# A change to a kernel

A Trainium2 kernel in raw Bass. Each change is traced through the code before it is run; then its result is given, and at the end why.

## The inputs

From the reference program:

~~~python
D_MODEL = 1024
BATCH = 1
SEQ = 1024
DEPTH = 1
DEC_BATCH = 8
DEC_SEQ = 8
PAST_LEN = 4096
PAGE_SIZE = 128
HEAD_DIM = 64
DILATED_GROUPS = ((128, 1), (512, 4), (2048, 16))
N_GROUPS = 3
H_A = 4
H_B = 4
D_A = N_GROUPS * H_A * HEAD_DIM
D_A_OUT = H_A * HEAD_DIM
D_B = H_B * HEAD_DIM
D_FF = 2816
CONV_W = 3
ROPE_THETA = 10000.0
EPS = 1e-6
Q_BLOCK = 128
SB_BIAS_INIT = -8.0
D_IN = 3 * D_A + 3 * D_B + 2 * D_MODEL
SPLITS = (D_A, 2 * D_A, 3 * D_A, 3 * D_A + D_B, 3 * D_A + 2 * D_B, 3 * D_A + 3 * D_B)
kernel_name = "hybrid_dilated_stickbreak_decoder_step"
_drawn_inputs = setup_inputs
def setup_inputs(seed: int = 0) -> dict:
    key = jax.random.key(seed)
    ks = jax.random.split(key, 24)
    f32 = jnp.float32
    def nrm(k, shape, scale):
        return jax.random.normal(k, shape, f32) * scale
    n_pages = PAST_LEN // PAGE_SIZE
    n_used = DEC_BATCH * n_pages
    n_pool = n_used + max(1, n_used // 4)
    perm = jax.random.permutation(ks[0], n_pool)
    page_table = perm[:n_used].reshape(DEC_BATCH, n_pages).astype(jnp.int32)
    win = [min(w, PAST_LEN) for (w, _) in DILATED_GROUPS]
    return {
        "x_prompt": nrm(ks[1], (BATCH, SEQ, D_MODEL), 1.0),
        "x_sample": nrm(ks[2], (DEC_BATCH, DEC_SEQ, D_MODEL), 1.0),
        "cache_kva1": nrm(ks[3], (DEPTH, DEC_BATCH, win[0], 2, H_A, HEAD_DIM), 1.0),
        "cache_kva2": nrm(ks[4], (DEPTH, DEC_BATCH, win[1], 2, H_A, HEAD_DIM), 1.0),
        "cache_kva3": nrm(ks[5], (DEPTH, DEC_BATCH, win[2], 2, H_A, HEAD_DIM), 1.0),
        "cache_kvb": nrm(ks[6], (DEPTH, n_pool, PAGE_SIZE, 2, H_B, HEAD_DIM), 1.0),
        "cache_conv": nrm(ks[7], (DEPTH, DEC_BATCH, CONV_W - 1, 2 * D_FF), 1.0),
        "page_table": page_table,
        "norm1_g": 1.0 + nrm(ks[8], (DEPTH, D_MODEL), 0.02),
        "w_in": nrm(ks[9], (DEPTH, D_MODEL, D_IN), D_MODEL ** -0.5),
        "b_gate": nrm(ks[10], (DEPTH, 2 * D_MODEL), 0.02),
        "w_proj_a": nrm(ks[11], (DEPTH, D_A_OUT, D_MODEL), D_A_OUT ** -0.5),
        "w_proj_b": nrm(ks[12], (DEPTH, D_B, D_MODEL), D_B ** -0.5),
        "w_o": nrm(ks[13], (DEPTH, D_MODEL, D_MODEL), D_MODEL ** -0.5),
        "norm2_g": 1.0 + nrm(ks[14], (DEPTH, D_MODEL), 0.02),
        "w_up": nrm(ks[15], (DEPTH, D_MODEL, 2 * D_FF), D_MODEL ** -0.5),
        "conv_w": nrm(ks[16], (DEPTH, CONV_W, 2 * D_FF), CONV_W ** -0.5),
        "conv_b": nrm(ks[17], (DEPTH, 2 * D_FF), 0.02),
        "w_down": nrm(ks[18], (DEPTH, D_FF, D_MODEL), D_FF ** -0.5),
        "sb_bias": SB_BIAS_INIT + nrm(ks[20], (DEPTH, H_B), 0.1),
        "norm_f_g": 1.0 + nrm(ks[19], (D_MODEL,), 0.02),
    }
def setup_inputs(seed=0):
    import zlib
    import numpy as np
    out = dict(_drawn_inputs(seed))
    spreads = {}
    factors = {'cache_kvb': 25.984,
     'norm1_g': 2.986,
     'b_gate': 8.0,
     'w_proj_b': 26.384,
     'norm2_g': 2.781,
     'conv_b': 3.682,
     'sb_bias': 64.0,
     'norm_f_g': 8.059}
    for name, (base, spread) in spreads.items():
        noise = np.random.default_rng([zlib.crc32(name.encode()), seed]).standard_normal(out[name].shape)
        drawn = base * np.exp(spread * noise) if base else spread * noise
        out[name] = __import__('jax').numpy.asarray(drawn.astype(out[name].dtype))
    for name, factor in factors.items():
        out[name] = (out[name] * factor).astype(out[name].dtype)
    return out
~~~

## The kernel

This version passes the check below. Parts that the changes do not touch are left out, as marked.

~~~python
from contextlib import ExitStack, contextmanager
import concourse.bass as bass
import numpy as np
from concourse import mybir
F32 = mybir.dt.float32
F32R = mybir.dt.float32r
I32 = mybir.dt.int32
ALU = mybir.AluOpType
ACT = mybir.ActivationFunctionType
AX = mybir.AxisListType
ds = bass.ds
P = 128
# ... lines 13 to 15 left out
QT = SEQ // P
NB = 8
NS = 8
# ... lines 19 to 22 left out
PAST = 4096
PAGE = 128
PAGES = PAST // PAGE
# ... lines 26 to 51 left out
def shape_constants():
# ... lines 53 to 82 left out
    after = (same & (group[:, None] > group[None, :])).astype(np.float32)
    fold = (column[:, None] == np.arange(4 * NS)[None, :]).astype(np.float32)
    c = np.ascontiguousarray
    return {
# ... lines 87 to 90 left out
        "maskp": mask.reshape(P, 3 * P), "maskd": dec, "after": after, "every": same.astype(np.float32), "fold": fold,
# ... lines 92 to 95 left out
    def sb(self, name, shape, dt=F32):
        return self.ctx.enter_context(self.nc.sbuf_tensor(f"{self.stage}_{name}", shape, dt))
# ... lines 98 to 109 left out
def front_stage(nc, K, a, o, hT_hi, hT_lo, zs, gs, copied):
    with stage(nc, "fr") as s:
# ... lines 112 to 261 left out
        def _(dve):
# ... lines 263 to 300 left out
            def rotate(p, t):
                n, half, i = rows_of(t), HD // 2, (p - PLAIN) * RT + t
                z = heads(zbank[t % 3], n)
                cos = cos_t[0:n, t * HD:(t + 1) * HD].unsqueeze(1).to_broadcast([n, WCH // HD, HD])
                sin = sin_t[0:n, t * HD:(t + 1) * HD].unsqueeze(1).to_broadcast([n, WCH // HD, HD])
# ... lines 306 to 433 left out
def prompt_dilated_stage(nc, K, a, o, zs, ls, oTd):
    with stage(nc, "pd") as s:
# ... lines 436 to 440 left out
        H, N = len(UNITS), 2 * len(UNITS)
        near = [[t - 1, t] if (g == 0 and t) or (g == 1 and t % 2) else [t] for g, t in UNITS]
        at = [2 * P * sum(len(k) for k in near[:u]) for u in range(H + 1)]
        pr = s.sb("pr", [P, 2, at[H]])
        pT = s.sb("pT", [P, 3, 512])
        oT = s.sb("oT", [P, 2, SEQ])
        mx, nm, den, lden, lse, share = (s.sb(n, [P, 2, 3, QT, 2]) for n in ("mx", "nm", "den", "lden", "lse", "share"))
        every = s.sb("every", [P, 2, 3, QT, 3, 2])
        top, total, least = s.sb("top", [P, 3 * QT, 2]), s.sb("total", [P, 3 * QT, 2]), s.sb("least", [P, 3 * QT, 2])
        sbank, tbank, obank = s.psum("sbank", 2048), s.psum("tbank", 1024), s.psum("obank", 1024)
# ... lines 451 to 454 left out
        lden_done, lse_done, chain, tops_done, powers_done, share_done = (s.sem(n) for n in (
            "lden_done", "lse_done", "chain", "tops_done", "powers_done", "share_done"))
        ls_stored, every_in = [s.sem(f"ls_stored{i}") for i in range(2)], [s.sem(f"every_in{i}") for i in range(2)]
        v_done, o_done, o_stored, copied = (s.sem(n) for n in ("v_done", "o_done", "o_stored", "copied"))
# ... lines 459 to 477 left out
        def _(sp):
# ... lines 479 to 492 left out
            for hp in range(2):
                sp.wait_ge(o_done, 2 * hp + 2)
# ... lines 495 to 504 left out
        def _(act):
# ... lines 506 to 512 left out
            def exps(n):
# ... lines 514 to 517 left out
                for h in range(2):
                    x = pr[:, hp, at[u] + h * wide:at[u] + h * wide + wide]
                    act.activation(x, x, ACT.Exp, bias=nm[:, hp, g, t, h:h + 1], scale=SCALE,
                                   accum_out=den[:, hp, g, t, h:h + 1]).then_inc(exp_done, 1)
                if t == QT - 1:
                    act.wait_ge(exp_done, 2 * n + 2)
                    act.activation(lden[:, hp, g, :, :], den[:, hp, g, :, :], ACT.Ln).then_inc(lden_done, 1)
# ... lines 525 to 527 left out
            def move_probs(n):
                if n >= 3:
                    act.wait_ge(v_done, n - 2)
                wide = at[n % H + 1] - at[n % H]
# ... lines 532 to 544 left out
        def _(dve):
            dve.wait_ge(mask_in, 16)
            def scores(n):
# ... lines 548 to 552 left out
                for h in range(2):
                    bank = (n % 2 * 2 + h) * 512
                    dve.tensor_tensor_reduce(
                        out=pr[:, hp, at[u] + h * wide:at[u] + h * wide + wide], in0=sbank[:, bank:bank + wide],
# ... lines 557 to 563 left out
            def shares(hp):
# ... lines 565 to 571 left out
                dve.tensor_tensor(x, x, top[:, :, :].unsqueeze(2).to_broadcast([P, 3 * QT, 3, 2]), ALU.subtract).then_inc(tops_done, 1)
# ... lines 573 to 577 left out
                dve.tensor_tensor(total[:, :, :], total[:, :, :], den[:, hp].rearrange("p g t h -> p (g t) h"), ALU.mult).then_inc(chain, 1)
# ... lines 579 to 581 left out
                for g in range(3):
                    dve.tensor_tensor(share[:, hp, g, :, :], every[:, hp, g, :, g, :], least[:, g * QT:g * QT + QT, :],
                                      ALU.mult).then_inc(share_done, 1)
                dve.wait_ge(share_done, 3 * hp + 3)
            def scale(n):
# ... lines 587 to 589 left out
                for h in range(2):
                    x = pr[:, hp, at[u] + h * wide:at[u] + h * wide + wide]
                    dve.tensor_scalar(x, x, share[:, hp, g, t, h:h + 1], None, ALU.mult).then_inc(scaled, 1)
            def read_out(hp):
                dve.wait_ge(v_done, (hp + 1) * H)
                for i in range(2):
                    dve.tensor_copy(oT[:, hp, i * 512:i * 512 + 512], obank[:, i * 512:i * 512 + 512]).then_inc(o_done, 1)
# ... lines 597 to 601 left out
            for hp in range(2):
                shares(hp)
# ... lines 604 to 609 left out
        def _(pe):
# ... lines 611 to 633 left out
            def turn_probs(n):
# ... lines 635 to 637 left out
                for j in range(2 * len(near[u])):
                    last = pe.transpose(tbank[:, e % 2 * 512 + j * P:e % 2 * 512 + j * P + P],
                                        pr[:, hp, at[u] + j * P:at[u] + j * P + P], K["ident"][:, :])
                last.then_inc(turned, 1)
            def values(n):
# ... lines 643 to 649 left out
                if n == H:
                    pe.wait_ge(o_done, 2)
                for j, kt in enumerate(keys):
                    for h in range(2):
# ... lines 654 to 656 left out
                        if g == 0:
                            last = pe.matmul(obank[part, t * P:t * P + P], v, p, start=(t % 4 == 0 and j == 0), stop=False,
                                             skip_group_check=True)
                        elif g == 1:
                            r, half = t // 2, t % 2
                            out = obank[part, half * 512:half * 512 + 512].rearrange("p (i r) -> p r i", r=4)[:, r, :]
                            last = pe.matmul(out, v, p, start=False, stop=False, skip_group_check=True)
                        else:
                            for half in range(2):
                                out = obank[part, half * 512:half * 512 + 512].rearrange(
# ... lines 667 to 682 left out
def prompt_stick_stage(nc, K, G, a, zs, oTd, extra_pool):
    with stage(nc, "ps") as s:
# ... lines 685 to 691 left out
        zbank, tbank, obank = s.psum("zbank", 2048), s.psum("tbank", 1024), s.psum("obank", 1024)
        row_in = [s.sem(f"row_in{t}") for t in range(QT)]
        small_in, bias_done, turned, moved, o_ready, o_done, o_stored = (s.sem(n) for n in (
            "small_in", "bias_done", "turned", "moved", "o_ready", "o_done", "o_stored"))
        z_ready, z_done, odds_done, soft_done, scanned, left_done, a_done = (s.sem(n) for n in (
            "z_ready", "z_done", "odds_done", "soft_done", "scanned", "left_done", "a_done"))
# ... lines 698 to 719 left out
        def _(sp):
# ... lines 721 to 728 left out
            sp.wait_ge(o_done, N)
# ... lines 730 to 781 left out
        def _(dve):
# ... lines 783 to 797 left out
            def scan(n):
                L = length(n // 2)
                dve.wait_ge(soft_done, n + 1)
                if n >= 4:
                    dve.wait_ge(a_done, n - 3)
                dve.tensor_tensor_scan(out=suffix[:, n % 4, 0:L][:, ::-1], data0=soft[:, n % 4, 0:L][:, ::-1],
                                       data1=K["ones"][:, 0:1].to_broadcast([P, L]), initial=0.0,
                                       op0=ALU.add, op1=ALU.mult).then_inc(scanned, 1)
            def weigh(n):
                L = length(n // 2)
                dve.wait_ge(left_done, n + 1)
                dve.tensor_tensor(odds[:, n % 8, 0:L], odds[:, n % 8, 0:L], suffix[:, n % 4, 0:L], ALU.mult).then_inc(a_done, 1)
            def read_out(p):
                qt, hp = PAIRS[p]
                dve.wait_ge(o_ready, p + 1)
                dve.tensor_copy(oT[:, hp, qt * P:qt * P + P], obank[:, p % 2 * 512:p % 2 * 512 + P]).then_inc(o_done, 1)
# ... lines 814 to 825 left out
        def _(pe):
# ... lines 827 to 852 left out
            def turn_weights(p, w):
                e = t_at[p, w]
                pe.wait_ge(a_done, 2 * p + 2)
# ... lines 856 to 863 left out
            def values(p, w):
                e, (qt, hp) = t_at[p, w], PAIRS[p]
                pe.wait_ge(moved, e + 1)
                if w == 0 and p >= 2:
                    pe.wait_ge(o_done, p - 1)
                for j in range(turned_blocks(p, w)):
                    kt = 2 * w + j
                    for h in range(2):
                        part, v = slice(h * HD, h * HD + HD), 512 + (2 * hp + h) * HD
                        last = pe.matmul(obank[part, p % 2 * 512:p % 2 * 512 + P], rows[:, kt, v:v + HD],
                                         aT[:, e % 3, (2 * j + h) * P:(2 * j + h) * P + P], start=(kt == 0), stop=(kt == qt),
                                         skip_group_check=True)
                if kt == qt:
                    last.then_inc(o_ready, 1)
            pe.wait_ge(small_in, 32)
            for it in range(-2, N + 1):
                if it + 2 < N:
                    if PAIRS[it + 2][1] == 0:
                        turn_rows(PAIRS[it + 2][0])
                    scores(it + 2)
                if it >= 1:
                    turn_weights(it - 1, 0)
                    for w in range(1, turns[it - 1]):
                        turn_weights(it - 1, w)
                        values(it - 1, w - 1)
                    values(it - 1, turns[it - 1] - 1)
def load_pages(eng, G, a, groups, first, last, consumed=None):
    for k in range(first, last):
        u, half = k % SLOTS, k % 2 * (PAGES // 2)
        pages = G["pages"][u // 2]
# ... lines 894 to 907 stand in the diff
                       a["cache1"][b].unsqueeze(1))[g]
                eng.dma_start(pages[:, half + 4 * g:half + 4 * g + (4 if g < 3 else 1), :], src).then_inc(G["page_in"][u][g], 16)
def sample_stage(nc, K, G, a, zs, oTd):
    with stage(nc, "sm") as s:
        C = 4 * NS
        HALF = PAGES // 2
        STICK = 2 * NB
        STEPS = STICK + NB
        G["pages"].append(s.sb("pages", [P, 2 * HALF, 512]))
        bias, bias_z, fold = s.sb("bias", [P, 1]), s.sb("bias_z", [P, 1]), s.sb("fold", [P, C])
        after, same = s.sb("after", [P, P]), s.sb("same", [P, P])
        mask = s.sb("mask", [P, 512])
        kt = s.sb("kt", [P, 2, 4, 512])
        rows = kt[0:SROWS].rearrange("p u x c -> p (u x c)")
        odds, soft, suffix, left = (s.sb(n, [P, 2, 512]) for n in ("odds", "soft", "suffix", "left"))
        awT = s.sb("awT", [P, 2, 4, P])
# ... lines 924 to 930 stand in the diff
        bias4, bias_c = s.sb("bias4", [P, 4]), s.sb("bias_c", [P, C])
        own, own01 = s.sb("own", [SROWS, NB * C]), s.sb("own01", [SROWS, NB * C])
        new_z, new_ex = s.sb("new_z", [SROWS, NB * C]), s.sb("new_ex", [SROWS, NB * C])
        spread, total = s.sb("spread", [SROWS, NB, 4, C]), s.sb("total", [P, NB])
        vnew = s.sb("vnew", [P, NB, 256])
        tbank, zbank, obank = s.psum("tbank", 1024), s.psum("zbank", 1024), s.psum("obank", 512)
        abank, xbank, ybank = s.psum("abank", 512), s.psum("xbank", 512), s.psum("ybank", 512)
        rows_in, small_in, own_in, vnew_in = (s.sem(n) for n in ("rows_in", "small_in", "own_in", "vnew_in"))
        rows_turned, zeroed, padded, chain_a, chain_d, new_z_ready, sum_ready, bias_done = (s.sem(n) for n in (
            "rows_turned", "zeroed", "padded", "chain_a", "chain_d", "new_z_ready", "sum_ready", "bias_done"))
        spread_done, total_ready, total_done = (s.sem(n) for n in ("spread_done", "total_ready", "total_done"))
        turned, moved = s.sem("turned"), [s.sem("act_moved"), s.sem("dve_moved")]
        z_ready, z_done, odds_done, soft_done, scanned, left_done, a_done = (s.sem(n) for n in (
            "z_ready", "z_done", "odds_done", "soft_done", "scanned", "left_done", "a_done"))
        carry_ready, nbias_done, factor_done, a_turned, a_moved, v_done = (s.sem(n) for n in (
            "carry_ready", "nbias_done", "factor_done", "a_turned", "a_moved", "v_done"))
        nm_done, mx_turned, top_found, top_done, top_spread, peak_done, share_done, least_done = (s.sem(n) for n in (
            "nm_done", "mx_turned", "top_found", "top_done", "top_spread", "peak_done", "share_done", "least_done"))
        near_done, o_done, x_ready, x_done, o_stored = (s.sem(n) for n in ("near_done", "o_done", "x_ready", "x_done", "o_stored"))
# ... lines 950 to 958 stand in the diff
            return G["pages"][k % SLOTS // 2][:, k % 2 * HALF + i, :]
        @block.sync
        def _(sp):
            sp.dma_start(rows[:, 0:ZC], zs[SEQ:ROWS, :]).then_inc(rows_in, 16)
            sp.dma_start(bias[:, :], a["stick_bias"]).then_inc(small_in, 16)
            sp.dma_start(bias4[:, :], a["sb_bias"].partition_broadcast(P)).then_inc(own_in, 16)
            sp.dma_start(own[:, :], a["own"][0:SROWS, :]).then_inc(own_in, 16)
            sp.dma_start(own01[:, :], a["own01"][0:SROWS, :]).then_inc(own_in, 16)
            sp.dma_start(new_v[:, :], zs[SEQ:ROWS, VB:VB + 256]).then_inc(own_in, 16)
            sp.dma_start(fold[:, :], a["fold"]).then_inc(small_in, 16)
            sp.dma_start(after[:, :], a["after"]).then_inc(small_in, 16)
            sp.dma_start(same[:, :], a["every"]).then_inc(small_in, 16)
            sp.dma_start(mask[:, :], a["maskd"]).then_inc(small_in, 16)
            for g in range(3):
                sp.dma_start(vnew[C + g * NS:C + (g + 1) * NS, :, :],
                             zs[SEQ:ROWS, VA + g * 256:VA + g * 256 + 256].rearrange("(b i) c -> i b c", i=NS)).then_inc(vnew_in, 16)
            load_pages(sp, G, a, (0, 1), 2, STEPS, v_done)
            sp.wait_ge(x_done, 4 * 2 * NB)
            sp.dma_start(oTd[:, 2:4, SEQ:ROWS], oT[:, :, :]).then_inc(o_stored, 16)
            sp.dma_start(oTd[:, 0:2, SEQ:ROWS], oT_a[:, :, :]).then_inc(o_stored, 16)
            sp.wait_ge(o_stored, 32)
        @block.gpsimd
        def _(pool):
            pool.wait_ge(rows_in, 16)
            load_pages(pool, G, a, (2, 3), 2, STEPS, v_done)
        def move(eng, k, e):
            u = e % 2
            n = 512 if is_stick(k) or e < 6 else P
            eng.wait_ge(turned, k * 8 + e + 1)
            if k:
                eng.wait_ge(z_ready, k)
            dst, src = kt[:, u, e // 2, 0:n], tbank[:, u * 512:u * 512 + n]
            if u == 0:
                eng.activation(dst, src, ACT.Copy).then_inc(moved[0], 1)
            else:
                eng.tensor_copy(dst, src).then_inc(moved[1], 1)
        @block.scalar
        def _(act):
            act.preload_act_table_set(EXP_LN)
            act.wait_ge(chain_d, 1)
            act.activation(new_ex[:, :], new_z[:, :], ACT.Abs).then_inc(chain_a, 1)
            act.wait_ge(chain_a, 1)
            act.activation(new_ex[:, :], new_ex[:, :], ACT.Exp, scale=-1.0).then_inc(chain_a, 1)
            act.wait_ge(chain_a, 2)
            act.activation(new_ex[:, :], new_ex[:, :], ACT.Ln, bias=1.0).then_inc(chain_a, 1)
            act.wait_ge(chain_d, 5)
            act.activation(new_aw[:, :, :].rearrange("p b c -> p (b c)"), new_z[:, :], ACT.Exp).then_inc(chain_a, 1)
            for e in range(0, 8, 2):
                move(act, 0, e)
            for k in range(STEPS):
                u, more = k % 2, k + 1 < STEPS
                if is_stick(k):
                    m = stick(k)
                    v = m % 2
                    act.wait_ge(z_done, k + 1)
                    act.activation(odds[:, u, :], odds[:, u, :], ACT.Exp, scale=SCALE).then_inc(odds_done, 1)
                    act.wait_ge(odds_done, m + 1)
                    if m >= 2:
                        act.wait_ge(scanned, m - 1)
                    act.activation(soft[:, v, :], odds[:, u, :], ACT.Ln, bias=1.0).then_inc(soft_done, 1)
                    if more:
# ... lines 1020 to 1026 stand in the diff
                        move(act, k + 1, 4)
                        move(act, k + 1, 6)
                    act.wait_ge(nbias_done, m + 1)
                    if k >= 2:
# ... lines 1031 to 1037 stand in the diff
                        act.wait_ge(share_done, b - 1)
                    act.activation(odds[:, u, :], odds[:, u, :], ACT.Exp, bias=nm[:, w:w + 1], scale=SCALE,
                                   accum_out=den[:, w:w + 1]).then_inc(a_done, 1)
                    if more:
                        for e in range(0, 8, 2):
                            move(act, k + 1, e)
                    act.wait_ge(peak_done, b + 1)
                    act.wait_ge(o_done, k - 1)
                    act.activation(factor[:, u:u + 1], peak[:, w:w + 1], ACT.Exp).then_inc(factor_done, 1)
        @block.vector
        def _(dve):
            dve.memset(qpad[:, :, :, :], 0.0).then_inc(zeroed, 1)
            dve.wait_ge(own_in, 64)
            dve.tensor_copy(bias_c[:, :].rearrange("p (h i) -> p h i", i=NS),
                            bias4[:, :].unsqueeze(2).to_broadcast([P, 4, NS])).then_inc(bias_done, 1)
            dve.wait_ge(zeroed, 1)
            dve.wait_ge(rows_turned, 2)
            for j in range(8):
                for h in range(2):
                    part, c = slice(h * HD, h * HD + HD), (2 * (j % 2) + h) * NS
                    dve.tensor_copy(qpad[part, j, :, c:c + NS],
                                    tbank[part, j * SROWS:(j + 1) * SROWS].rearrange("p (b i) -> p b i", i=NS)).then_inc(padded, 1)
            dve.tensor_copy(new_kT[:, :, :].rearrange("p j c -> p (j c)"), tbank[:, 512:1024]).then_inc(padded, 1)
            dve.wait_ge(new_z_ready, 1)
            dve.wait_ge(bias_done, 1)
            dve.scalar_tensor_tensor(out=new_z[:, :].rearrange("p (b c) -> p b c", b=NB),
                                     in0=zbank[0:SROWS, 0:wide].rearrange("p (b c) -> p b c", b=NB), scalar=SCALE,
                                     in1=bias_c[0:SROWS, :].unsqueeze(1).to_broadcast([SROWS, NB, C]),
                                     op0=ALU.mult, op1=ALU.add).then_inc(chain_d, 1)
            dve.wait_ge(chain_a, 3)
            dve.scalar_tensor_tensor(out=new_ex[:, :], in0=new_z[:, :], scalar=0.0, in1=new_ex[:, :],
# ... lines 1069 to 1073 left out
            dve.wait_ge(chain_d, 4)
            dve.tensor_tensor(new_z[:, :], new_z[:, :], own[:, :], ALU.add).then_inc(chain_d, 1)
            dve.tensor_copy(spread[:, :, :, :], new_sp[:, :, :].unsqueeze(2).to_broadcast([SROWS, NB, 4, C])).then_inc(spread_done, 1)
            dve.wait_ge(small_in, 80)
            dve.tensor_scalar(bias_z[:, :], bias[:, :], 1.0 / SCALE, None, ALU.mult).then_inc(total_done, 1)
            dve.wait_ge(total_ready, 1)
            dve.tensor_copy(total[:, :], ybank[:, 256:256 + NB]).then_inc(total_done, 1)
            dve.wait_ge(total_done, 2)
            for e in range(1, 8, 2):
                move(dve, 0, e)
            def exponents(k):
                u = k % 2
                dve.wait_ge(z_ready, k + 1)
                if k >= 2:
                    dve.wait_ge(a_turned, k - 1)
                dve.tensor_scalar(odds[:, u, :], zbank[:, u * 512:u * 512 + 512], bias_z[:, :], Z_MAX / SCALE,
                                  ALU.add, ALU.min).then_inc(z_done, 1)
            def suffix_sums(k):
                m, v = stick(k), stick(k) % 2
                dve.wait_ge(soft_done, m + 1)
                if m >= 2:
                    dve.wait_ge(carry_ready, m)
                    dve.wait_ge(left_done, m - 1)
                dve.tensor_tensor_scan(out=suffix[:, v, ::-1], data0=soft[:, v, ::-1],
                                       data1=K["ones"][:, 0:1].to_broadcast([P, 512]), initial=0.0,
                                       op0=ALU.add, op1=ALU.mult).then_inc(scanned, 1)
            def weights(k):
                u, m = k % 2, stick(k)
                dve.wait_ge(left_done, m + 1)
                dve.tensor_tensor(odds[:, u, :], odds[:, u, :], left[:, m % 2, :], ALU.mult).then_inc(a_done, 1)
            def carried(k):
# ... lines 1105 to 1128 stand in the diff
                if b >= 2:
# ... lines 1130 to 1141 stand in the diff
                u = k % 2
                dve.wait_ge(a_turned, k + 1)
                if k >= 2:
# ... lines 1145 to 1169 stand in the diff
                    for h in range(2):
                        part, c = slice(h * HD, h * HD + HD), (2 * hp + h) * NS
                        dve.tensor_tensor(oT_a[part, hp, b * NS:b * NS + NS], xbank[part, hp * C + c:hp * C + c + NS],
                                          parts[part, c:c + NS], ALU.mult).then_inc(x_done, 1)
            for k in range(STEPS):
                more = k + 1 < STEPS
                if is_stick(k):
                    exponents(k)
                    suffix_sums(k)
# ... lines 1179 to 1186 stand in the diff
                        read_out(k - 1)
                    if more:
                        move(dve, k + 1, 5)
                        move(dve, k + 1, 7)
                    carried(k)
                    move_weights(k)
                else:
                    maxima(k)
# ... lines 1195 to 1209 stand in the diff
                pe.wait_ge(rows_in, 16)
                for which, base in enumerate((QA, KA)):
                    for j in range(8):
                        c = base + j * P if j < 6 else (QB, KB)[which] + (j - 6) * P
                        last = pe.transpose(tbank[:, which * 512 + j * SROWS:which * 512 + (j + 1) * SROWS],
                                            rows[:, c:c + P], K["ident"][0:SROWS, 0:SROWS])
                    last.then_inc(rows_turned, 1)
                pe.wait_ge(padded, 17)
                for hp in range(2):
                    last = pe.matmul(zbank[0:SROWS, 0:wide], new_kT[:, 6 + hp, :],
                                     qpad[:, 6 + hp, :, :].rearrange("p b c -> p (b c)"), start=(hp == 0), stop=(hp == 1))
                last.then_inc(new_z_ready, 1)
                pe.wait_ge(chain_d, 3)
                pe.matmul(abank[0:SROWS, 0:wide], K["later"][0:SROWS, 0:SROWS],
                          new_sp[:, :, :].rearrange("p b c -> p (b c)"), start=True, stop=True).then_inc(sum_ready, 1)
                pe.wait_ge(spread_done, 1)
                for b in range(NB):
                    last = pe.matmul(ybank[:, 256 + b:257 + b], spread[:, b, :, :].rearrange("p g c -> p (g c)"),
                                     K["ones"][0:SROWS, 0:1], start=True, stop=True)
                last.then_inc(total_ready, 1)
                pe.wait_ge(total_done, 2)
            def turn(k):
                for e in range(8):
                    g, hp = e // 2, e % 2
                    i = k * 8 + e
                    if hp == 0:
                        pe.wait_ge(G["page_in"][k % SLOTS][g], landed(k, g))
                    if i >= 2:
                        pe.wait_ge(moved[hp], i // 2)
                    for j in range(4 if is_stick(k) or g < 3 else 1):
                        last = pe.transpose(tbank[:, hp * 512 + j * P:hp * 512 + j * P + P],
                                            page(k, 4 * g + j)[:, hp * P:hp * P + P], K["ident"][:, :])
                    last.then_inc(turned, 1)
            def scores(k):
                for hp in range(2):
# ... lines 1245 to 1251 stand in the diff
                            last = pe.matmul(zbank[C * g:C * g + C, z0:z0 + 512], qpad[:, 6 + hp, b, :],
                                             kt[:, hp, g, :], start=(hp == 0), stop=(hp == 1), tile_position=(0, C * g))
                else:
                    for hp in range(2):
                        for j in range(4):
                            pe.matmul(zbank[C * j:C * j + C, z0:z0 + P], qpad[:, 2 + hp, b, :], kt[:, hp, 0, j * P:j * P + P],
                                      start=(hp == 0), stop=False, tile_position=(0, C * j), skip_group_check=True)
                        for j in range(4):
                            pe.matmul(zbank[C * j:C * j + C, z0 + P:z0 + 3 * P], qpad[:, 4 + hp, b, :],
                                      kt[:, hp, 1 + j // 2, j % 2 * 2 * P:j % 2 * 2 * P + 2 * P],
                                      start=False, stop=False, tile_position=(0, C * j), skip_group_check=True)
                        for j in range(4):
                            pe.matmul(zbank[C * j:C * j + C, z0 + 3 * P:z0 + 4 * P], qpad[:, hp, b, :], kt[:, hp, 3, 0:P],
                                      start=False, stop=(hp == 1), tile_position=(0, C * j), skip_group_check=True)
                    for g in range(3):
                        for hp in range(2):
                            c = z0 + 3 * P + C + g * NS
                            last = pe.matmul(zbank[0:C, c:c + NS], qpad[:, 2 * g + hp, b, :],
                                             new_kT[:, 2 * g + hp, b * NS:b * NS + NS], start=(hp == 0), stop=(hp == 1),
                                             tile_position=(0, 0), skip_group_check=True)
                last.then_inc(z_ready, 1)
            def carry(k):
                m = stick(k)
# ... lines 1275 to 1296 stand in the diff
            def turn_weights(k):
                pe.wait_ge(a_done, k + 1)
                if k:
                    pe.wait_ge(a_moved, k)
                for j in range(4):
                    last = pe.transpose(abank[:, j * P:j * P + P], odds[:, k % 2, j * P:j * P + P], K["ident"][:, :])
                last.then_inc(a_turned, 1)
            def values(k):
                u = k % 2
                if k:
                    pe.wait_ge(o_done, k)
                pe.wait_ge(a_moved, k + 1)
                def add(g, w, v, first, final, row=0):
                    return pe.matmul(obank[C * g:C * g + C, 0:256], w, v, start=first, stop=final,
                                     tile_position=(row, C * g), skip_group_check=True)
                if is_stick(k):
                    for j in range(4):
# ... lines 1314 to 1320 stand in the diff
                        for g in range(4):
                            add(g, awT[:, u, j, C * g:C * g + C], page(k, at(g))[:, 256:512], j == 0, False)
                    for g in range(4):
                        part = slice(C * g, C * g + C)
                        last = add(g, awT[part, u, 3, part], page(k, 12)[part, 256:512], False, g > 0, C * g)
                        if g == 0:
                            last.then_inc(near_done, 1)
                    pe.wait_ge(near_done, b + 1)
# ... lines 1329 to 1348 stand in the diff
            turn(0)
            pe.wait_ge(small_in, 80)
            scores(0)
            for k in range(STEPS):
                if k + 1 < STEPS:
                    turn(k + 1)
                if is_stick(k):
                    carry(k)
                else:
                    turn_maxima(k)
                turn_weights(k)
                if k + 1 < STEPS:
                    scores(k + 1)
# ... lines 1362 to 1371 stand in the diff
        PAIRS = FT // 2
        TAPS = 11
        HC = D // 2
        YS = 4
        words = lambda *shape: [P, *shape]
        def shared(*sets):
            got, most = [], max(sum(int(np.prod(shape[1:])) for _, shape, _ in tiles) for tiles in sets)
            for tiles in sets:
                with ExitStack() as ctx:
                    for name, shape, dt in tiles:
                        got.append(ctx.enter_context(nc.sbuf_tensor(f"tl_{name}", shape, dt)))
            s.sb(f"room{len(s.sems)}_{sets[0][0][0]}", [P, most])
            return got
        T_hi, T_lo = s.sb("T_hi", [P, KD, ROWS], F32R), s.sb("T_lo", [P, KD, ROWS], F32R)
        o_hi, o_lo, x2 = shared((("o_hi", words(4, ROWS), F32R), ("o_lo", words(4, ROWS), F32R)), (("x2", words(RT, D), F32),))
        wo0_hi, wo0_lo, up_hi, up_lo, y, junk, gain_f = shared(
            (("wo0_hi", words(KD, HC), F32R), ("wo0_lo", words(KD, HC), F32R)),
            (("up_hi", words(2, KD, 2 * P), F32R), ("up_lo", words(2, KD, 2 * P), F32R)),
            (("y", words(YS, D), F32), ("junk", words(D), F32), ("gain_f", words(D), F32)))
        wp_hi, wp_lo, wo1_hi, wo1_lo, f_hi, f_lo, dn_hi, dn_lo0 = shared(
            (("wp_hi", words(4, D), F32R), ("wp_lo", words(4, D), F32R)),
            (("wo1_hi", words(KD, HC), F32R), ("wo1_lo", words(KD, HC), F32R)),
            (("f_hi", words(2, ROWS), F32R), ("f_lo", words(2, ROWS), F32R), ("dn_hi", words(2, D), F32R), ("dn_lo0", words(D), F32R)))
        oT, gate, part, gain, xn, c, dn_raw, dn_lo1 = shared(
            (("oT", words(4, ROWS), F32),),
            (("gate", words(2, ROWS), F32), ("part", words(2, ROWS), F32)),
            (("gain", words(D), F32), ("xn", words(2, D), F32)),
            (("c", words(2, ROWS), F32), ("dn_raw", words(D), F32), ("dn_lo1", words(D), F32R)))
        raw = s.sb("raw", [P, 2 * D])
        cw, cb = s.sb("cw", [P, 3, 2 * FT]), s.sb("cb", [P, 2 * FT])
        before = s.sb("before", [P, 2 * FT, 2 * NB])
# ... lines 1403 to 1890 left out
def program(nc, a, o, scratch):
    zs, gs, oTd = scratch["zs"], scratch["gs"], scratch["oTd"]
    with ExitStack() as ctx:
# ... lines 1894 to 1910 left out
        with ExitStack() as c1:
            s1 = Store(nc, c1, "pg")
            G = {"pages": [s1.sb("pages", [P, PAGES, 512])], "table": s1.sb("table", [1, NB * PAGES], I32), "table_in": s1.sem("table_in"),
# ... lines 1914 to 1921 left out
def kernel(**inputs):
# ... lines 1923 to 1927 left out
    feeds = {
# ... lines 1929 to 1937 left out
        "page_table": arr("page_table").reshape(1, NB * PAGES),
# ... lines 1939 to 1971 left out
~~~

## The check

Each version is built for the chip and then run in the instruction-level simulator with its race detector on. The run must end, and the outputs must be finite and agree with the reference within bounds. A version can fail by a data race, a semaphore race, a deadlock, NaN or inf, wrong values, a read of memory that it has not written, or a refusal by the build. The simulator fills memory that was never written with NaN and refuses most reads of bytes that still belong to an earlier tile. The race detector takes semaphore waits and drains, with what follows from them, as order. Queue order serves between TensorE's matmuls and transposes, except in the row-tile case below; on another engine it does not order a compute instruction's write after an earlier compute instruction's read, whatever the distance. It also counts as data races, when nothing orders them, two engines on one PSUM bank and 32-partition quadrant, reads included; two matmuls from different row tiles of one tiling mode into one bank and quadrant; and two Pool instructions in which different Q7 cores both read or both write the same 16 partitions, the cores being counted from each operand's start partition. A wait on an engine's compute instruction covers its earlier compute instructions. Most reads of SBUF or PSUM bytes last written under another tensor's name are refused, padding included.

## Change 1, to the kernel above

~~~diff
--- before.py
+++ after.py
@@ -894,14 +894,14 @@
         if k >= SLOTS:
             eng.wait_ge(consumed, k - SLOTS + 1)
         for g in groups:
-            if k % 3 < 2:
-                at = k // 3 * PAGES + PAGES // 2 * (1 - k % 3) + 4 * g
+            if k < 2 * NB:
+                at = k // 2 * PAGES + PAGES // 2 * (1 - k % 2) + 4 * g
                 with eng.Fori(0, 4) as j:
                     page = eng.value_load(G["table"][0:1, ds(j + at, 1)], min_val=0, max_val=NPOOL - 1)
                     eng.dma_start(pages[:, ds(j + (half + 4 * g), 1), :],
                                   a["pool"][ds(page, 1), :, :].rearrange("a p c -> p a c")).then_inc(G["page_in"][u][g], 16)
             else:
-                b = k // 3
+                b = k - 2 * NB
                 src = (a["cache2"][b].rearrange("(k r) c -> k r c", r=4),
                        a["cache3"][b].rearrange("(k r) c -> k r c", r=16)[:, 0:4, :],
                        a["cache3"][b].rearrange("(k r) c -> k r c", r=16)[:, 4:8, :],
@@ -924,7 +924,7 @@
         nbias, factor = s.sb("nbias", [P, 2]), s.sb("factor", [P, 2])
         mx, nm, den, share, peak, least = (s.sb(n, [P, 2]) for n in ("mx", "nm", "den", "share", "peak", "least"))
         top, tops4, parts = s.sb("top", [1, C]), s.sb("tops4", [1, 2, 4, C]), s.sb("parts", [P, C])
-        out = s.sb("out", [P, 3, 256])
+        out = s.sb("out", [P, 4, 256])
         oT, oT_a = s.sb("oT", [P, 2, SROWS]), s.sb("oT_a", [P, 2, SROWS])
         qpad, new_kT = s.sb("qpad", [P, 8, NB, C]), s.sb("new_kT", [P, 8, SROWS])
         new_sp, new_aw, new_v = s.sb("new_sp", [SROWS, NB, C]), s.sb("new_aw", [SROWS, NB, C]), s.sb("new_v", [SROWS, 256])
@@ -950,9 +950,11 @@
         wide = NB * C
         block = s.ctx.enter_context(nc.Block())
         def is_stick(k):
-            return k % 3 < 2
+            return k < STICK
         def stick(k):
-            return k // 3 * 2 + k % 3
+            return min(k, STICK)
+        def folded(k):
+            return k // 2 + 1 if is_stick(k) else NB + k - STICK + 1
         def landed(k, g):
             return sum(64 if is_stick(i) else 16 for i in range(k % SLOTS, k + 1, SLOTS))
         def page(k, i):
@@ -1020,7 +1022,7 @@
                         move(act, k + 1, 0)
                     act.wait_ge(scanned, m + 1)
                     if m >= 2:
-                        act.wait_ge(a_done, k - 2)
+                        act.wait_ge(a_done, k - 1)
                     act.activation(left[:, v, :], suffix[:, v, :], ACT.Exp, scale=-1.0).then_inc(left_done, 1)
                     if more:
                         move(act, k + 1, 2)
@@ -1031,7 +1033,7 @@
                         act.wait_ge(o_done, k - 1)
                     act.activation(factor[:, u:u + 1], nbias[:, v:v + 1], ACT.Exp).then_inc(factor_done, 1)
                 else:
-                    b = k // 3
+                    b = k - STICK
                     w = b % 2
                     act.wait_ge(nm_done, b + 1)
                     if b >= 2:
@@ -1105,24 +1107,24 @@
                 m, v = stick(k), stick(k) % 2
                 dve.wait_ge(carry_ready, m + 1)
                 if m >= 2:
-                    dve.wait_ge(factor_done, k - 2)
+                    dve.wait_ge(factor_done, k - 1)
                 dve.scalar_tensor_tensor(out=nbias[:, v:v + 1], in0=ybank[:, 128:129], scalar=-1.0,
                                          in1=total[:, m // 2:m // 2 + 1], op0=ALU.mult, op1=ALU.subtract).then_inc(nbias_done, 1)
             def maxima(k):
-                u, b = k % 2, k // 3
+                u, b = k % 2, k - STICK
                 w = b % 2
                 dve.wait_ge(z_ready, k + 1)
                 dve.wait_ge(a_turned, k - 1)
                 if b >= 2:
                     dve.wait_ge(peak_done, b - 1)
                     dve.wait_ge(mx_turned, b - 1)
-                    dve.wait_ge(a_done, k - 5)
+                    dve.wait_ge(a_done, k - 1)
                 dve.tensor_tensor_reduce(out=odds[:, u, :], in0=zbank[:, u * 512:u * 512 + 512], in1=mask[:, :], scale=1.0,
                                          scalar=-3e38, op0=ALU.add, op1=ALU.max, accum_out=mx[:, w:w + 1]).then_inc(z_done, 1)
                 dve.wait_ge(z_done, k + 1)
                 dve.tensor_scalar(nm[:, w:w + 1], mx[:, w:w + 1], -SCALE, None, ALU.mult).then_inc(nm_done, 1)
             def tops(k):
-                b = k // 3
+                b = k - STICK
                 dve.wait_ge(mx_turned, b + 1)
                 dve.tensor_reduce(top[:, :], ybank[0:1, 384:512].rearrange("p (g c) -> p c g", g=4), AX.X, ALU.max).then_inc(top_found, 1)
                 dve.wait_ge(top_found, b + 1)
@@ -1130,12 +1132,12 @@
                     dve.wait_ge(top_spread, b - 1)
                 dve.tensor_copy(tops4[:, b % 2, :, :], top[:, :].unsqueeze(1).to_broadcast([1, 4, C])).then_inc(top_done, 1)
             def peaks(k):
-                b = k // 3
+                b = k - STICK
                 w = b % 2
                 dve.wait_ge(top_spread, b + 1)
                 dve.wait_ge(nm_done, b + 1)
                 if b >= 2:
-                    dve.wait_ge(factor_done, k - 5)
+                    dve.wait_ge(factor_done, k - 1)
                 dve.scalar_tensor_tensor(out=peak[:, w:w + 1], in0=ybank[:, 129:130], scalar=-SCALE, in1=nm[:, w:w + 1],
                                          op0=ALU.mult, op1=ALU.subtract).then_inc(peak_done, 1)
             def move_weights(k):
@@ -1145,25 +1147,24 @@
                     dve.wait_ge(v_done, k - 1)
                 dve.tensor_copy(awT[:, u, :, :].rearrange("p j c -> p (j c)"), abank[:, :]).then_inc(a_moved, 1)
             def read_out(k):
-                u, b = k % 2, k // 3
-                w = b % 2
+                u = k % 2
                 dve.wait_ge(v_done, k + 1)
                 dve.wait_ge(factor_done, k + 1)
-                if b:
-                    dve.wait_ge(x_ready, 2 * b - 1 if is_stick(k) else 2 * b)
+                if k >= 4:
+                    dve.wait_ge(x_ready, folded(k - 4))
                 if not is_stick(k):
                     dve.wait_ge(a_done, k + 1)
-                    dve.tensor_tensor(share[:, w:w + 1], den[:, w:w + 1], factor[:, u:u + 1], ALU.mult).then_inc(share_done, 1)
-                dve.tensor_scalar(out[:, k % 3, :], obank[:, 0:256], factor[:, u:u + 1], None,
+                    dve.tensor_tensor(share[:, u:u + 1], den[:, u:u + 1], factor[:, u:u + 1], ALU.mult).then_inc(share_done, 1)
+                dve.tensor_scalar(out[:, k % 4, :], obank[:, 0:256], factor[:, u:u + 1], None,
                                   ALU.mult).then_inc(o_done, 1)
             def place(b):
-                dve.wait_ge(x_ready, 2 * b + 1)
+                dve.wait_ge(x_ready, b + 1)
                 for hp in range(2):
                     for h in range(2):
                         part, c = slice(h * HD, h * HD + HD), hp * C + (2 * hp + h) * NS
                         dve.tensor_copy(oT[part, hp, b * NS:b * NS + NS], xbank[part, c:c + NS]).then_inc(x_done, 1)
             def place_shared(b):
-                dve.wait_ge(x_ready, 2 * b + 2)
+                dve.wait_ge(x_ready, NB + b + 1)
                 dve.reciprocal(parts[:, :], xbank[:, 2 * C:3 * C]).then_inc(least_done, 1)
                 dve.wait_ge(least_done, b + 1)
                 for hp in range(2):
@@ -1179,8 +1180,8 @@
                     if more:
                         move(dve, k + 1, 1)
                     weights(k)
-                    if k >= 4 and k % 3 == 1:
-                        place(k // 3 - 1)
+                    if k >= 4 and k % 2 == 0:
+                        place(k // 2 - 2)
                     if more:
                         move(dve, k + 1, 3)
                     if k:
@@ -1195,15 +1196,17 @@
                     if more:
                         for e in range(1, 8, 2):
                             move(dve, k + 1, e)
-                    if k >= 5:
-                        place_shared(k // 3 - 1)
+                    if k in (STICK, STICK + 2):
+                        place(k // 2 - 2)
+                    if k >= STICK + 3:
+                        place_shared(k - STICK - 3)
                     read_out(k - 1)
                     tops(k)
                     move_weights(k)
                     peaks(k)
-            place(NB - 1)
             read_out(STEPS - 1)
-            place_shared(NB - 1)
+            for b in range(NB - 3, NB):
+                place_shared(b)
         @block.tensor
         def _(pe):
             def new_rows():
@@ -1245,7 +1248,7 @@
                     pe.wait_ge(moved[hp], 4 * k + 4)
                 if k >= 2:
                     pe.wait_ge(z_done, k - 1)
-                z0, b = k % 2 * 512, k // 3
+                z0, b = k % 2 * 512, k // 2 if is_stick(k) else k - STICK
                 if is_stick(k):
                     for hp in range(2):
                         for g in range(4):
@@ -1275,22 +1278,20 @@
                 pe.wait_ge(scanned, m + 1)
                 if m:
                     pe.wait_ge(nbias_done, m)
-                if k >= 3:
-                    pe.wait_ge(peak_done, k // 3)
                 late = m % 2 == 0
                 last = pe.matmul(ybank[:, 128:129], after[:, :], suffix[:, m % 2, 0:1], start=True, stop=late)
                 if not late:
                     last = pe.matmul(ybank[:, 128:129], same[:, :], suffix[:, (m - 1) % 2, 0:1], start=False, stop=True)
                 last.then_inc(carry_ready, 1)
             def turn_maxima(k):
-                b = k // 3
+                b = k - STICK
                 pe.wait_ge(z_done, k + 1)
                 pe.wait_ge(nbias_done, stick(k))
                 if b:
                     pe.wait_ge(peak_done, b)
                 pe.transpose(ybank[0:1, 384:512], mx[:, b % 2:b % 2 + 1], K["ident"][:, :]).then_inc(mx_turned, 1)
             def spread_tops(k):
-                b = k // 3
+                b = k - STICK
                 pe.wait_ge(top_done, b + 1)
                 pe.matmul(ybank[:, 129:130], tops4[:, b % 2, :, :].rearrange("p g c -> p (g c)"), K["ones"][0:1, 0:1],
                           start=True, stop=True).then_inc(top_spread, 1)
@@ -1314,7 +1315,7 @@
                         for g in range(4):
                             last = add(g, awT[:, u, j, C * g:C * g + C], page(k, 4 * g + j)[:, 256:512], j == 0, j == 3)
                 else:
-                    b = k // 3
+                    b = k - STICK
                     if b == 0:
                         pe.wait_ge(vnew_in, 48)
                     for j, at in enumerate((lambda g: g, lambda g: 4 + 2 * g, lambda g: 5 + 2 * g)):
@@ -1329,20 +1330,20 @@
                     last = add(0, awT[C:C + 3 * NS, u, 3, 0:C], vnew[C:C + 3 * NS, b, :], False, True, C)
                 last.then_inc(v_done, 1)
             def turn_out(b):
-                pe.wait_ge(o_done, 3 * b + 2)
+                pe.wait_ge(o_done, 2 * b + 2)
                 if b:
-                    pe.wait_ge(x_done, 4 * 2 * b)
+                    pe.wait_ge(x_done, 4 * b)
                 for hp in range(2):
                     x = xbank[:, hp * C:hp * C + C]
                     pe.matmul(x, new_v[:, hp * P:hp * P + P], new_aw[:, b, :], start=True, stop=False)
                     for u in range(2):
-                        last = pe.matmul(x, out[:, u, hp * P:hp * P + P], fold[:, :], start=False, stop=(u == 1))
+                        last = pe.matmul(x, out[:, (2 * b + u) % 4, hp * P:hp * P + P], fold[:, :], start=False, stop=(u == 1))
                 last.then_inc(x_ready, 1)
             def turn_out_shared(b):
-                pe.wait_ge(o_done, 3 * b + 3)
-                pe.wait_ge(x_done, 4 * (2 * b + 1))
+                pe.wait_ge(o_done, STICK + b + 1)
+                pe.wait_ge(x_done, 4 * (NB + b))
                 for hp in range(2):
-                    pe.matmul(xbank[:, hp * C:hp * C + C], out[:, 2, hp * P:hp * P + P], fold[:, :], start=True, stop=True)
+                    pe.matmul(xbank[:, hp * C:hp * C + C], out[:, b % 4, hp * P:hp * P + P], fold[:, :], start=True, stop=True)
                 pe.matmul(xbank[:, 2 * C:3 * C], share[:, b % 2:b % 2 + 1].to_broadcast([P, P]), fold[:, :],
                           start=True, stop=True).then_inc(x_ready, 1)
             new_rows()
@@ -1362,10 +1363,11 @@
                 if not is_stick(k):
                     spread_tops(k)
                 values(k)
-                if k >= 3 and is_stick(k):
-                    (turn_out if k % 3 == 0 else turn_out_shared)(k // 3 - 1)
-                if k + 1 == STEPS:
-                    turn_out(NB - 1)
+                if k >= 3 and k % 2 and k <= STICK + 1:
+                    turn_out(k // 2 - 1)
+                if k >= STICK + 2:
+                    turn_out_shared(k - STICK - 2)
+            turn_out_shared(NB - 2)
             turn_out_shared(NB - 1)
 def tail_stage(nc, K, a, o, gs, oTd):
     with stage(nc, "tl") as s:
~~~

### Trace

1. The diff, in order.
   - `load_pages`: the page order becomes 16 stick steps, then 8 dilated steps. It touches `pages`, `page_in` and the table index.
   - `out` grows from 3 to 4 planes, 1 KiB per partition.
   - `is_stick`, `stick`, new `folded`.
   - ACT: the `a_done` wait for `left`, and dilated `b = k - STICK`.
   - DVE: the waits in `carried`, `maxima` and `peaks`, and the index in `tops`.
   - `read_out`: one `x_ready` wait for `k >= 4`; `share`, `den` and `factor` indexed by `u`; `out` by `k % 4`.
   - `place` and `place_shared`: new `x_ready` values, loop positions and tail.
   - PE: `scores` batch index; `carry` loses its `peak_done` wait; `turn_maxima`, `spread_tops` and `values` indices; `turn_out` and `turn_out_shared` waits, planes and positions.

2. Page loading. STEPS = 24, STICK = 16. For k=0, `at` = 16+4g (batch 0, later half); k=1 gives 4g; k=15 gives 7*32+4g. k=16 gives b=0 and k=23 gives b=7. `landed` sums 64 or 16 per use of a slot by the same `is_stick`, so the counts follow the loads. `folded` and the rest are defined before use. The space total cannot be formed from the printed lines, and growth is 1 KiB.

3. Stick waits on ACT. `left[:, v]` at step k was read by `weights(k-2)`, whose `a_done` count is k-1. The wait is now `act.wait_ge(a_done, k - 1)`: k=2 needs 1, k=15 needs 14. These match. `factor[:, u]` was read by `read_out(k-2)`, and `o_done` k-1 covers it.

4. Does `a_done` become ambiguous where its incrementing engine changes? At k=16 ACT increments it after `nm_done` 1, which DVE raises after `weights(15)`. A wait on that DVE instruction covers its earlier ones, so 16 precedes 17.

5. Stick waits on DVE and PE. `nbias[:, v]` was read by the factor of step k-2, count k-1, and the new wait says k-1. `suffix[:, v]` is rewritten after `carry_ready` m, which covers an odd `carry(m-1)` that read both planes. The `peak_done` wait removed from `carry` protected ybank from a dilated step's read. All carries now run before any maximum, so that reader does not exist yet. `turn_maxima(16)` waits `nbias_done` 16, the last DVE read of column 128.

6. Dilated waits. `maxima` at k=18 waits `a_turned` 17 and `a_done` 17, so the exponential of step 16 has finished with `nm[:, 0]`. At k=16, `a_turned` 15 covers the turn of `odds[:, 0]` in step 14. `peaks` at k=18 waits `factor_done` 17, the reader of `peak[:, 0]`. `den[:, w]` at b=2 waits `share_done` 1. b%2 equals k%2 because 16 is even, so `u` and `w` name the same columns.

7. Schedule of xbank users. PE runs `turn_out(b)` at k=2b+3: b=0 at 3, b=6 at 15, b=7 at 17. `turn_out_shared(b)` runs at k=18+b: 0 at 18, 5 at 23, then 6 and 7 after the loop. DVE runs `place` 0..5 at k=4..14, 6 at 16, 7 at 18; `place_shared(0)` at 19 through `place_shared(4)` at 23, then 5, 6, 7 in the tail. `x_ready` counts are b+1 and 8+b+1, in PE order.

8. Deadlock question. `turn_out(1)` at k=5 needs `x_done` 4, given by `place(0)` at DVE k=4, which needs `x_ready` 1 from PE k=3. `turn_out_shared(0)` at 18 needs 32, the four increments of each of eight `place` calls, the last at DVE k=18. `turn_out_shared(5)` needs 52, met by `place_shared(4)` at DVE k=23, whose `x_ready` 13 came at PE k=22. The final count is 64 = `4 * 2 * NB`. No cycle appears.

9. `out` planes. `read_out(k)` overwrites the plane of k-4. k=4 waits `folded(0)`=1, k=7 waits 2, k=19 waits `folded(15)`=8, k=20 waits 9, k=23 waits `folded(19)`=12. Each covers the fold of step k-4. `turn_out(b)` reads planes (2b+u)%4, and `turn_out_shared` reads b%4 = (16+b)%4. The planes are sound.

10. `share` still has only two columns: `s.sb(n, [P, 2])`. `read_out(k)` writes `share[:, u]`, which `turn_out_shared(b-2)` reads as `share[:, b % 2:b % 2 + 1]`. The needed count is `x_ready` 8+(b-2)+1, while the direct wait covers only b-4. Does something else supply it? `read_out(18)`, b=2, sits in DVE iteration 19 after `place_shared(0)`, which waits 9: covered. `read_out(20)`, b=4, follows `place_shared(2)` (11). `read_out(22)`, b=6, follows `place_shared(4)` (13). All loop cases are closed by that earlier DVE wait.

11. The tail differs. After the loop comes `read_out(STEPS - 1)` first, then `for b in range(NB - 3, NB): place_shared(b)`. `read_out(23)`, b=7, writes `share[:, 1:2]`. Its previous reader is `turn_out_shared(5)`, signalled by `x_ready` 14. The highest `x_ready` DVE has waited for by then is 13 from `place_shared(4)`, and `folded(19)` adds 12.

12. Can `v_done` 24 close it? In PE iteration 23 the order is `values(k)`, raising `v_done` to 24, and only then `turn_out_shared(k - STICK - 2)` = `turn_out_shared(5)`. The increment precedes the reading matmul. `factor_done` 24 and `a_done` 24 come from ACT, which never waits `x_ready`. In the other direction, `turn_out_shared(5)` waits `o_done` 22 and `x_done` 52, both earlier than `read_out(23)`. So the VectorE write of `share[:, 1:2]` and the TensorE read of the same column for batch 5 have no order either way. The Trainium skill (architecture overview) says engines run in parallel and synchronise only through semaphores, calling unsynced access to one memory a real hazard.

13. Remaining places. `place_shared(5)` waits `x_ready` 14 and comes after the write, so it is too late to help. `turn_out_shared(6)` reads column 0 and `o_done` 23 covers its input. `turn_out_shared(7)` waits `o_done` 24. `parts` and `least_done` stay on one engine with their wait.

14. Weighing. Counts, planes and schedule are consistent, and no hang or unwritten read was found. The one fault is the unordered pair on `share[:, 1:2]` at the last step, present on every schedule as a missing order. Numbers might also go wrong for batch 5, but the race is met first. The forecast is a data race.

Verdict before the run: it fails with a data race (chance of passing: 4 in 100).

### Result

The version failed with a data race.

~~~text
RaceCondition: Single-core race (core 0)
WRITE(sm_share) without proper synchronization with prior op READ(sm_share) which is PE instruction #5133, but this WRITE is only synchronized with PE instructions through #5130.
Prior Instruction I-12499 :  PE Matmult out=[dt.float32@sm_xbank_set+64:[[512, 128], [1, 32]]] in=[dt.float32@sm_fold_set:[[32, 128], [1, 32]], dt.float32@sm_share_set+1:[[2, 128], [0, 128]]] start_tensor_calc=True stop_tensor_calc=True tile_size=(128, 128) tile_position=(0, 0)  update:S[sm_x_ready]++1
Current Instruction I-10212 : DVE TensorTensor wait:S[sm_a_done]>=24 out=[dt.float32@sm_share_set+1:[[2, 128], [1, 1]]] in=[dt.float32@sm_den_set+1:[[2, 128], [1, 1]], dt.float32@sm_factor_set+1:[[2, 128], [1, 1]]] op=AluOpType.mult  update:S[sm_share_done]++1
~~~

## Trying a fix

Steps 10 to 12 of the trace found this fault. The DVE write of `sm_share_set+1`, with its `sm_a_done` >= 24 wait, is `read_out(23)`; PE #5133 is the batch 5 matmul of `turn_out_shared`. The write must follow `x_ready` 14, for which `place_shared(5)` already waits, so that call belongs in front.

~~~diff
--- before.py
+++ after.py
@@ -1205,6 +1205,7 @@
                     move_weights(k)
                     peaks(k)
+            place_shared(NB - 3)
             read_out(STEPS - 1)
-            for b in range(NB - 3, NB):
+            for b in range(NB - 2, NB):
                 place_shared(b)
         @block.tensor
~~~

`place_shared(5)` waits `x_ready` 14 before the write, the same order that already guards batches 2 to 6. The new risk is a cycle, but `turn_out_shared(5)` needs only `o_done` 22 and `x_done` 52, and `values(23)` only `o_done` 23, all earlier. `turn_out_shared(6)` still finds `x_done` 56. No count or space changes. What remains is a fault hidden behind this one in left-out lines, which the recounted waits make unlikely. Chance of passing: 91 in 100.

The patched version passed the check.

The run confirms that `place_shared(5)` ahead of `read_out(23)` orders the `share` write, and that no second fault was hidden; the patched version was not run on a chip. It cures the fault and keeps the change whole, giving up the overlap of the last `read_out` with `turn_out_shared(5)`. No other printed place needs mending. "`values(23)` only `o_done` 23" is false: it also waits `a_moved` 24, raised earlier by `move_weights(23)`.

## Why change 1 failed

The deciding rule, that engines run in parallel and only semaphores order them, is in the Trainium skill's architecture overview. The old kernel used two columns as well, but its dilated `read_out` waited `x_ready` `2 * b`, which covered the shared fold of batch b-1 and so also that of b-2. A chip is exposed too: batch 7's share could replace batch 5's before it is read (not run).

The trace in hindsight. The forecast was right. Step 11 decided it, and step 12 ruled out `v_done` 24 as a cover. Step 10's loop cases recount correctly: batches 2, 4 and 6 need 9, 11 and 13 and have them. The first result settles the doubt about `share` only. The patched version moves one call in the tail and leaves the loop, the other counts and the `out` planes alone; its pass supports steps 7 to 9 on them.

To carry over. When a result buffer is deepened and its reuse wait is relaxed to match, check every smaller buffer that relied on the old wait, and recount its last write after the loop, where the in-loop waits that covered it no longer come first.
